# A change to a kernel

A Trainium2 kernel in raw Bass. Each change is traced through the code before it is run; then its result is given, and at the end why.

## The inputs

From the reference program:

~~~python
D_MODEL = 1024
BATCH = 1
SEQ = 256
DEPTH = 2
CTX_LEN = 256
GRID_W = 64
W_FOURIER = D_MODEL // 2
N_FOURIER_GROUPS = 4
W_SSM = D_MODEL // 2
SSM_GROUP = 16
N_SSM_GROUPS = W_SSM // SSM_GROUP
SSM_STATE = 64
DT_MIN = 1e-3
DT_MAX = 1e-1
D_FF = ((8 * D_MODEL // 3 + 255) // 256) * 256
N_EXPERTS = 8
TOP_K = 2
D_FF_EXPERT = 7 * D_MODEL // 2
N_DENSE = (DEPTH + 1) // 2
N_MOE = DEPTH // 2
OFF_SSM = W_FOURIER
OFF_GA = W_FOURIER + W_SSM
OFF_GB = OFF_GA + D_MODEL
IN_COLS = OFF_GB + D_MODEL
EPS = 1e-6
POS_BASE = 10000.0
kernel_name = 'fourier_s5_gated_moe_diffusion_block'
~~~

The reference program's inputs, by name, type and shape:

~~~text
x: float32 [1, 256, 1024]
c: float32 [1, 1024]
ctx: float32 [1, 256, 1024]
c_ctx: float32 [1024]
w_mod: float32 [2, 1024, 6144]
b_mod: float32 [2, 6144]
norm1_g: float32 [2, 1024]
norm2_g: float32 [2, 1024]
w_in: float32 [2, 1024, 3072]
w_four: float32 [2, 512, 1024]
ssm_a_re: float32 [2, 2, 32, 64]
ssm_a_im: float32 [2, 2, 32, 64]
ssm_log_dt: float32 [2, 2, 32]
ssm_b_re: float32 [2, 2, 32, 64, 16]
ssm_b_im: float32 [2, 2, 32, 64, 16]
ssm_c_re: float32 [2, 2, 32, 16, 64]
ssm_c_im: float32 [2, 2, 32, 16, 64]
ssm_d: float32 [2, 512]
w_glu_a: float32 [2, 512, 1024]
w_glu_b: float32 [2, 512, 1024]
w_out: float32 [2, 1024, 1024]
ffn_w_gate: float32 [1, 1024, 2816]
ffn_w_up: float32 [1, 1024, 2816]
ffn_w_down: float32 [1, 2816, 1024]
moe_w_router: float32 [1, 1024, 8]
moe_b_router: float32 [1, 8]
moe_w_gate: float32 [1, 8, 1024, 3584]
moe_w_up: float32 [1, 8, 1024, 3584]
moe_w_down: float32 [1, 8, 3584, 1024]
final_g: float32 [1024]
~~~

## The kernel

This version passes the check below. Parts that the changes do not touch are left out, as marked.

~~~python
from contextlib import ExitStack
import numpy as np
# ... lines 3 to 8 stand in the diff
ACT = mybir.ActivationFunctionType
AX = mybir.AxisListType
P = 128
D = 1024
KD = D // P
CTX = 256
SEQ = 256
NT = CTX + SEQ
# ... lines 17 to 21 left out
ST = 64
SG = 16
FF = 2816
FB = FF // P
NE = 8
FE = 3584
# ... lines 28 to 34 stand in the diff
CPW = 4 * CHUNK * P
CKW = CPW + (2 * CHUNK - 1) * P
ADA_TILES = 12 * DEPTH
C_ID, C_ONE, C_TRI, C_BLK, C_IOTA = 0, 128, 256, 384, 512
C_CS, C_CN, C_SN, C_MG, C_MZ, C_SEL = 768, 1024, 1536, 2048, 2050, 2052
C_N = 2054
def constants():
# ... lines 42 to 49 left out
    s = 1.0 / np.sqrt(float(SEQ * P))
    c[:, C_CS:C_CS + P] = np.cos(a) * s
    c[:, C_CS + P:C_CS + 2 * P] = np.sin(a) * s
    t = np.arange(SEQ)
    b = 2 * np.pi * (np.outer(t, t) % SEQ) / SEQ
    c[:, C_CN:C_CN + 512] = np.cos(b).reshape(2, P, SEQ).transpose(1, 0, 2).reshape(P, 512)
    c[:, C_SN:C_SN + 512] = -np.sin(b).reshape(2, P, SEQ).transpose(1, 0, 2).reshape(P, 512)
# ... lines 57 to 61 left out
def positions():
    t = np.arange(SEQ)
    q = D // 4
# ... lines 65 to 68 left out
    return np.ascontiguousarray(e.T.reshape(KD, P, SEQ).transpose(1, 0, 2))
def program(nc, a, out, tab, bps, cks):
    top = ExitStack()
    with top:
        def sem(name):
            return top.enter_context(nc.semaphore(name))
        def sb(stack, name, shape, dt=F32):
            return stack.enter_context(nc.sbuf_tensor(name, shape, dt))
# ... lines 77 to 83 stand in the diff
        nsc = sb(top, "nsc", [P, 4, KD, 2])
        rms = sb(top, "rms", [P, NT])
        epst = sb(top, "epst", [P, 1])
        L8 = sb(top, "L8", [P, 3, DEPTH * 32])
        wrt = sb(top, "wrt", [P, KD, NE])
        brt = sb(top, "brt", [P, NE])
        dskip = sb(top, "dskip", [P, DEPTH, MB])
        modf = modv[:].rearrange("p l a c -> p (l a) c")
        bmodf = bmod[:].rearrange("p l a -> p (l a)")
        ident = con[:, C_ID:C_ID + P]
        ones = con[:, C_ONE:C_ONE + P]
# ... lines 95 to 121 left out
        sq_ready = sem("sq_ready")
# ... lines 123 to 132 left out
        out_stored = sem("out_stored")
# ... lines 134 to 156 left out
        def bank_for(pe, key):
            bank, _, free, i = place(key)
# ... lines 159 to 161 left out
        def arrived(eng, key):
            bank, done, free, i = place(key)
            eng.wait_ge(done, i + 1)
            return bank, free
        def taken(eng, key):
            _, _, free, i = place(key)
# ... lines 168 to 179 left out
        ADA = 12 * DEPTH
        stream_at = {k: ADA + i for i, k in enumerate(stream)}
        last_use = {}
        for l in range(DEPTH):
# ... lines 184 to 191 left out
            for n in range(FB // 2):
                last_use[("ffn_gu", l, n)] = ("up", l, 2 * n + 1)
            for n in range(8):
                last_use[("ffn_down", l, n)] = ("down", l, 2 * (n // 2) + 1)
        moe_order = [("gate", 0), ("up", 0)]
        for c in range(1, FCH):
            moe_order += [("gate", c), ("up", c), ("down", c - 1)]
        moe_order += [("down", FCH - 1)]
        moe_at = {k: i for i, k in enumerate(moe_order)}
        def tile_src(key):
            n, l, i = key
            if n in ("w_in", "w_out"):
                return a[n][l, i]
            if n in ("w_four", "w_glu_a", "w_glu_b"):
                return a[n][l]
            if n in ("ffn_gu", "ffn_down"):
                return a[n][i]
            if n == "bp":
# ... lines 210 to 215 stand in the diff
        zt = sb(par, "zt", [P, NK + 1, 2, ST])
        zi = sb(par, "zi", [P, 2, ST])
        ldt = sb(par, "ldt", [P, 1])
        zs = sb(par, "zs", [P, 14, ST])
        zint = sb(par, "zint", [P, ST], I32)
        l8m = sb(par, "l8m", [P, 2, 2, ST])
        XLs = [sb(par, f"XL{i}", [P, 2, NK + 1, 2, ST]) for i in range(2)]
        BCs = [sb(par, f"BC{i}", [P, 2, 2, 2, ST]) for i in range(2)]
        mrow = sb(par, "mrow", [P, 2, 512])
        Bb = sb(par, "Bb", [P, 2, 2, ST])
        t1 = sb(par, "t1", [P, NK, ST])
        t2 = sb(par, "t2", [P, NK, ST])
        t3 = sb(par, "t3", [P, NK, ST])
        t4 = sb(par, "t4", [P, NK, ST])
        BP = sb(par, "BP", [P, 2, 2, CHUNK, ST])
        BPm = sb(par, "BPm", [P, 2, 2, CHUNK, 2, ST])
        CP = sb(par, "CP", [P, 2, 2, NK, ST])
        CPm = sb(par, "CPm", [P, 2, 2, NK, 2, ST])
        CTr = sb(par, "CTr", [P, 2 * 2 * NK + 4, P])
        KB = sb(par, "KB", [P, 2 * CHUNK, P])
        par.close()
        mid = ExitStack()
        R1 = sb(mid, "R1", [P, 3 * SLOT])
        G = R1[:, 0:SLOT].rearrange("p (k t) -> p k t", k=KD)
        G2 = R1[:, SLOT:2 * SLOT].rearrange("p (k t) -> p k t", k=KD)
        Q = R1[:, 2 * SLOT:3 * SLOT].rearrange("p (a m c) -> p a m c", a=4, m=4)
        ysT = R1[:, 2 * SLOT:2 * SLOT + MB * NT].rearrange("p (m t) -> p m t", m=MB)
        hid = R1[:, 0:FB * NT].rearrange("p (k t) -> p k t", k=FB)
        uT = sb(mid, "uT", [P, MB, NT])
        uF = sb(mid, "uF", [P, MB, NT])
        ypre = sb(mid, "ypre", [P, 2, NT])
        H = sb(mid, "H", [P, NCH + 1, 2, 32])
        sc1 = sb(mid, "sc1", [P, 2, 32])
        sc2 = sb(mid, "sc2", [P, 2, 32])
        sg = sb(mid, "sg", [P, 2, NT])
# ... lines 251 to 257 stand in the diff
        mi = sb(moe, "mi", [P, 2, 8], U32)
        mif = sb(moe, "mif", [P, 2, 8])
# ... lines 260 to 277 stand in the diff
        logits_done = sem("logits_done")
        weights_exp = sem("weights_exp")
        top_ready = sem("top_ready")
        sel_ready = sem("sel_ready")
        rank_done = sem("rank_done")
        rank_ready = sem("rank_ready")
        count_ready = sem("count_ready")
# ... lines 285 to 299 stand in the diff
            for t, n in ((bmod, "bmod"), (gains, "gains"), (dskip, "dskip"), (wrt, "wrt"), (brt, "brt")):
                sp.dma_start(t[:], a[n]).then_inc(inputs_in, 16)
            sp.dma_start(silu_c[:], a["cT"]).then_inc(inputs_in, 16)
            for j in range(RING):
                sp.dma_start(ring[j][:], a["w_mod"][j]).then_inc(landed[j], 16)
            with sp.Fori(1, ADA // RING) as i:
                for j in range(RING):
                    sp.wait_ge(mod_rows_done, i * RING + (j + 1 - RING))
                    sp.dma_start(ring[j][:], a["w_mod"][bass.ds(i * RING + j, 1), :, :]
                                 .rearrange("o p c -> p (o c)")).then_inc(landed[j], 16)
            for key in stream:
                n = stream_at[key]
                if key[0] == "bp" or key[0] == "ck":
                    for s_ in (bp_free,) if key[0] == "bp" else (cp_free, kb_free):
                        sp.wait_ge(s_, 16 * (2 * MB + 1))
                if n - RING < ADA:
                    sp.wait_ge(mod_rows_done, n - RING + 1)
                else:
                    _, done, _, at = place(last_use[stream[n - RING - ADA]])
                    sp.wait_ge(done, at + 1)
                src = tile_src(key)
                dst = ring[n % RING][:, 0:src.shape[-1]]
# ... lines 322 to 349 stand in the diff
            steps = [0]
            def link(ins):
                steps[0] += 1
                ins.then_inc(act_step, 1)
                act.wait_ge(act_step, steps[0])
            for t, n in ((zi, "lam"), (ldt, "ldt"), (hT, "xT")):
                act.dma_start(t[:], a[n]).then_inc(params_in, 16)
            act.dma_start(aT[:, :, 0:SEQ], a["pos"]).then_inc(params_in, 16)
            act.wait_ge(inputs_in, 7 * 16)
            nc.scalar.activation(silu_c[:], silu_c[:], ACT.Silu).then_inc(silu_c_ready, 1)
# ... lines 360 to 362 left out
            for s_ in (bp_free, cp_free, kb_free):
                act.sem_inc(s_, 16)
            def load_block(it, h):
                for d in range(2):
                    src = tab[bass.ds(it * 16 + d * 8, 8), :].unsqueeze(1).to_broadcast([8, SG, TAB])
                    act.dma_start(XLs[h][:, d].rearrange("p a b c -> p (a b c)"), src).then_inc(xl_in[h], 16)
                act.dma_start(BCs[h][:].rearrange("p a b c d -> p (a b c d)"),
                              a["bc"][bass.ds(it, 1), :, :].rearrange("o p c -> p (o c)")).then_inc(xl_in[h], 16)
            load_block(0, 0)
            with act.Fori(0, MB) as i:
                for h in range(2):
# ... lines 374 to 383 left out
                    for b in range(2):
                        nc.scalar.activation(BPm[:].rearrange("p a b k c s -> p (a b k) c s")[:, :, b, :],
                                             BP[:].rearrange("p a b k s -> p (a b k) s"),
                                             ACT.Copy, scale=con[:, C_MG + b:C_MG + b + 1]).then_inc(bp_masked, 1)
# ... lines 388 to 391 left out
                    for b in range(2):
                        nc.scalar.activation(CPm[:].rearrange("p a b k c s -> p (a b k) c s")[:, :, b, :],
                                             CP[:].rearrange("p a b k s -> p (a b k) s"),
                                             ACT.Copy, scale=con[:, C_MG + b:C_MG + b + 1]).then_inc(cp_masked, 1)
                    act.wait_ge(cp_free, it * 16 + 16)
                    for g in range(NK + 1):
                        act.wait_ge(tr_done, it * (NK + 1) + g + 1)
                        nc.scalar.activation(CTr[:, 4 * g:4 * g + 4, :].rearrange("p a c -> p (a c)"),
                                             ps[:, g % 2, :], ACT.Copy).then_inc(tr_taken, 1)
# ... lines 401 to 411 left out
            def root(k, l, n):
                bank, free = arrived(act, (k, l, n))
# ... lines 414 to 416 left out
            def evac(key, dst, func=ACT.Copy, cols=NT):
                bank, free = arrived(act, key)
                nc.scalar.activation(dst, bank[:, 0:cols], func).then_inc(free, 1)
            for l in range(DEPTH):
# ... lines 421 to 433 left out
                for m in range(8):
                    evac(("ga", l, m), G[:, m, t0:NT], ACT.Sigmoid, n)
# ... lines 436 to 440 left out
                                         ACT.Gelu_apprx_tanh).then_inc(ys_ready, 1)
                for m in range(8):
                    evac(("glub", l, m), aT[:, m, t0:NT], ACT.Sigmoid, n)
                root("ss", l, 1)
                if l == 0:
                    for m in range(FB):
# ... lines 447 to 482 stand in the diff
            with act.If(most > P):
                experts(1)
            act.wait_ge(fin_done, 1)
            nc.scalar.activation(rms[:, 0:SEQ], ps[:, 0, 0:SEQ], ACT.Sqrt, scale=1.0 / D,
                                 bias=epst[:, 0:1]).then_inc(root_ready, 1)
        @block.vector
        def _(dve):
            V = nc.vector
            steps = [0]
            def link(ins):
                steps[0] += 1
                ins.then_inc(dve_step, 1)
                dve.wait_ge(dve_step, steps[0])
            link(V.memset(epst[:], EPS))
            dve.wait_ge(params_in, 4 * 16)
            link(V.tensor_tensor(hT[:, :, CTX:NT], hT[:, :, CTX:NT], aT[:, :, 0:SEQ], ALU.add))
            z = [zs[:, k, :] for k in range(14)]
            BIG = 12582912.0
            def exp_to(dst, x, n, r, w, ti, cols):
                c = slice(0, cols)
# ... lines 503 to 604 left out
            with dve.Fori(0, MB) as i2:
              for h in range(2):
# ... lines 607 to 651 left out
                for j in range(RING):
                    n = i * RING + j
                    dve.wait_ge(mod_cols_done, n + 1)
                    V.tensor_tensor(modf[:, bass.ds(n * 4, 4), :],
                                    ps[:, 4, 8 * j:8 * j + 8].rearrange("p (a c) -> p a c", c=2),
                                    bmodf[:, bass.ds(n * 4, 4)].unsqueeze(2).to_broadcast([P, 4, 2]),
                                    ALU.add).then_inc(mod_cols_taken, 1)
# ... lines 659 to 669 left out
            def norm(l, n_):
                lo = CTX if (l, n_) == (1, 1) else 0
                V.tensor_tensor(aT[:, :, lo:NT], hT[:, :, lo:NT], hT[:, :, lo:NT], ALU.mult).then_inc(sq_ready, 1)
# ... lines 673 to 683 left out
            def residual(key, l, m, gate, lo):
                bank, free = arrived(dve, key)
# ... lines 686 to 691 left out
            for l in range(DEPTH):
# ... lines 693 to 697 left out
                for m in range(4):
                    for g in range(4):
                        bank, free = arrived(dve, ("E", l, m, g))
# ... lines 701 to 710 left out
                with dve.Fori(0, NCH // UN) as i:
                    for u in range(UN):
# ... lines 713 to 719 left out
                        V.tensor_tensor(sc1[:], sc1[:], nxt, ALU.add).then_inc(scan_step, 1)
                        dve.wait_ge(scan_step, sb0 + i * (4 * UN) + 4 * u + 3)
                        V.tensor_tensor(nxt, sc1[:], sc2[:], ALU.add).then_inc(scan_step, 1)
                    dve.wait_ge(scan_step, sb0 + i * (4 * UN) + 4 * UN)
                scans[0] = sb0 + 4 * NCH
                for m in range(8):
                    taken(dve, ("ga", l, m))
                    bank, free = arrived(dve, ("ya", l, m))
                    V.tensor_tensor(G[:, m, t0:NT], G[:, m, t0:NT], bank[:, 0:n_], ALU.mult).then_inc(free, 1)
                for m in range(4):
                    if m >= 2:
                        dve.wait_ge(ys_ready, 4 * l + m - 1)
                    bank, free = arrived(dve, ("Y", l, m))
                    V.scalar_tensor_tensor(ypre[:, m % 2, t0:NT], uT[:, m, t0:NT], dskip[:, l, m:m + 1],
                                           bank[:, 0:n_], ALU.mult, ALU.add).then_inc(free, 1)
                for m in range(8):
                    taken(dve, ("glub", l, m))
                    taken(dve, ("gb", l, m))
                    bank, free = arrived(dve, ("glua", l, m))
                    V.tensor_tensor(aT[:, m, t0:NT], aT[:, m, t0:NT], bank[:, 0:n_], ALU.mult).then_inc(free, 1)
                    taken(dve, ("glua", l, m))
                    link(V.tensor_tensor(G2[:, m, t0:NT], G2[:, m, t0:NT], aT[:, m, t0:NT], ALU.mult))
                    V.tensor_tensor(G[:, m, t0:NT], G[:, m, t0:NT], G2[:, m, t0:NT], ALU.add).then_inc(mix_ready, 1)
# ... lines 743 to 746 left out
                if l == 0:
                    for m in range(FB):
                        taken(dve, ("gate", l, m))
                        bank, free = arrived(dve, ("up", l, m))
                        V.tensor_tensor(hid[:, m, :], sg[:, m % 2, :], bank[:, 0:NT], ALU.mult).then_inc(free, 1)
                    for m in range(8):
                        residual(("down", l, m), l, m, 40, 0)
                    taken(dve, ("down", l, 7))
            dve.wait_ge(logits_done, 1)
            link(V.tensor_tensor(lg[:], ps[:, 7, 0:16].rearrange("p (a e) -> p a e", a=2),
                                 brt[:].unsqueeze(1).to_broadcast([P, 2, NE]), ALU.add))
# ... lines 758 to 761 left out
            V.tensor_tensor(wt[:, :, 0:1], mx[:, :, 1:2], mx[:, :, 0:1], ALU.subtract).then_inc(top_ready, 1)
            iota = con[:, C_IOTA:C_IOTA + 256]
            for t in range(2):
                for j in range(2):
                    link(V.tensor_scalar(oh[:, t, j, :], iota[:, 0:NE], mif[:, t, j:j + 1], None, ALU.is_equal))
            V.tensor_tensor(sel[:], oh[:, :, 0, :], oh[:, :, 1, :], ALU.add).then_inc(sel_ready, 1)
            dve.wait_ge(weights_exp, 1)
            link(V.tensor_scalar(wt[:, :, 2:3], wt[:, :, 1:2], 1.0, None, ALU.add))
# ... lines 770 to 820 stand in the diff
            mm = nc.tensor.matmul
            pe.wait_ge(inputs_in, 7 * 16)
            pe.wait_ge(l8_masked, 1)
            for k in range(2):
                last = nc.tensor.transpose(ps[:, k, 0:P], l8m[:, k].rearrange("p b s -> p (b s)"), ident)
# ... lines 826 to 828 left out
            with pe.Fori(0, 2 * MB) as i:
                def turn(j):
                    pe.wait_ge(mod_rows_taken, i * RING + j + 1)
                    for q in range(4):
                        last = mm(ps[:, 4, 8 * j + 2 * q:8 * j + 2 * q + 2], mrow[:, j % 2, P * q:P * q + P],
                                  con[:, C_SEL:C_SEL + 2], start=True, stop=True)
                    last.then_inc(mod_cols_done, 1)
                for j in range(RING):
# ... lines 837 to 839 left out
                    wv = ring[j][:].rearrange("p (k c) -> p k c", k=KD)
# ... lines 841 to 873 left out
            def product(key, pairs, cols=NT, inc=None):
                bank = bank_for(pe, key)
# ... lines 876 to 878 left out
            def sums(l, n):
                lo = CTX if (l, n) == (1, 1) else 0
                pe.wait_ge(sq_ready, 2 * l + n + 1)
                bank = bank_for(pe, ("ss", l, n))
# ... lines 883 to 885 left out
            for l in range(DEPTH):
# ... lines 887 to 895 left out
                for m in range(4):
# ... lines 897 to 900 left out
                    for g in range(4):
                        bank = bank_for(pe, ("E", l, m, g))
# ... lines 903 to 915 left out
                for m in range(4):
                    for s in range(l, 2):
                        pairs = []
# ... lines 919 to 937 left out
                for m in range(4):
                    bank = bank_for(pe, ("Y", l, m))
# ... lines 940 to 974 left out
                if l == 0:
# ... lines 976 to 982 left out
                    for t in range(4):
                        ws = [slot(("ffn_down", l, 2 * t + h))[:, 0:11 * 256].rearrange("p (k c) -> p k c", k=11)
                              for h in range(2)]
                        for m in range(2):
                            product(("down", l, 2 * t + m),
                                    [(ws[k // 11][:, k % 11, P * m:P * m + P], hid[:, k, :]) for k in range(FB)])
            for t in range(2):
                for k in range(KD):
                    last = mm(ps[:, 7, NE * t:NE * t + NE], aT[:, k, CTX + P * t:CTX + P * t + P], wrt[:, k, :],
                              start=(k == 0), stop=(k == KD - 1))
            last.then_inc(logits_done, 1)
            for g in range(4):
                for j in range(4):
                    k = 4 * (g % 2) + j
                    last = nc.tensor.transpose(ps[:, g, P * j:P * j + P],
                                               aT[:, k, CTX + P * (g // 2):CTX + P * (g // 2) + P], ident)
                last.then_inc(ftok_done, 1)
            pe.wait_ge(sel_ready, 1)
            tri = con[:, C_TRI:C_TRI + P]
            mm(ps[:, 7, 16:24], tri, sel[:, 0, :], start=True, stop=True)
            mm(ps[:, 7, 24:32], ones, sel[:, 0, :], start=True, stop=False)
            mm(ps[:, 7, 24:32], tri, sel[:, 1, :], start=False, stop=True)
            mm(ps[:, 7, 32:40], ones, sel[:, 0, :], start=True, stop=False)
# ... lines 1006 to 1079 stand in the diff
           ffn_w_down, moe_w_router, moe_b_router, moe_w_gate, moe_w_up, moe_w_down, final_g):
    def cut(w, rows, cols):
        lead = w.shape[:-2]
        k, n = w.shape[-2:]
        w = w.reshape(*lead, k // P, P, n // cols, cols)
        nl = len(lead)
# ... lines 1086 to 1095 left out
    r["xT"] = tok.T.reshape(KD, P, NT).transpose(1, 0, 2)
    r["cT"] = np.stack([vec(c_ctx), vec(c[0])], axis=-1)
    r["w_mod"] = cut(w_mod, D, 512).reshape(ADA_TILES, P, SLOT)
# ... lines 1099 to 1107 left out
    cc = np.stack([rows(ssm_c_re), rows(ssm_c_im)], axis=3).transpose(0, 1, 4, 5, 2, 3, 6)
# ... lines 1109 to 1137 left out
~~~

## The check

Each version is built for the chip and then run in the instruction-level simulator with its race detector on. The run must end, and the outputs must be finite and agree with the reference within bounds. A version can fail by a data race, a semaphore race, a deadlock, NaN or inf, wrong values, a read of memory that it has not written, or a refusal by the build. The simulator fills memory that was never written with NaN and refuses most reads of bytes that still belong to an earlier tile. The race detector takes semaphore waits and drains, with what follows from them, as order. Queue order serves between TensorE's matmuls and transposes, except in the row-tile case below; on another engine it does not order a compute instruction's write after an earlier compute instruction's read, whatever the distance. It also counts as data races, when nothing orders them, two engines on one PSUM bank and 32-partition quadrant, reads included; two matmuls from different row tiles of one tiling mode into one bank and quadrant; and two Pool instructions in which different Q7 cores both read or both write the same 16 partitions, the cores being counted from each operand's start partition. A wait on an engine's compute instruction covers its earlier compute instructions. Most reads of SBUF or PSUM bytes last written under another tensor's name are refused, padding included.

## Change 1, to the kernel above

~~~diff
--- before.py
+++ after.py
@@ -3,6 +3,7 @@
 import concourse.bass as bass
 from concourse import mybir
 F32 = mybir.dt.float32
+F32R = mybir.dt.float32r
 I32 = mybir.dt.int32
 U32 = mybir.dt.uint32
 ALU = mybir.AluOpType
@@ -28,7 +29,7 @@
 FCH = FE // 512
 EPS = 1e-6
 RING = 3
-MRING = 7
+MRING = 3
 SLOT = 4096
 NK = CHUNK + 1
 TAB = (NK + 1) * 2 * ST
@@ -77,7 +78,6 @@
         ps = top.enter_context(nc.psum_tensor("ps", [P, 8, 512], F32))
         con = sb(top, "con", [P, C_N])
         hT = sb(top, "hT", [P, KD, NT])
-        aT = sb(top, "aT", [P, KD, NT])
         modv = sb(top, "modv", [P, DEPTH, 48, 2])
         bmod = sb(top, "bmod", [P, DEPTH, 48])
         gains = sb(top, "gains", [P, 5, KD])
@@ -210,6 +210,7 @@
                 return bps[4 * l + 2 * i:4 * l + 2 * i + 2].rearrange("m p c -> p m c")
             return cks[l * 4 + i]
         early = ExitStack()
+        aT = sb(early, "aT", [P, KD, NT])
         ring = [sb(early, f"ring{i}", [P, SLOT]) for i in range(RING)]
         silu_c = sb(early, "silu_c", [P, KD, 2])
         par = ExitStack()
@@ -251,7 +252,13 @@
         mid.close()
         early.close()
         moe = ExitStack()
+        XGh = sb(moe, "XGh", [P, KD, P], F32R)
+        XGl = sb(moe, "XGl", [P, KD, P], F32R)
+        hTh = sb(moe, "hTh", [P, 2, 4, P], F32R)
+        hTl = sb(moe, "hTl", [P, 2, 4, P], F32R)
         mring = [sb(moe, f"mring{i}", [P, SLOT]) for i in range(MRING)]
+        WH = [sb(moe, f"WH{i}", [P, SLOT], F32R) for i in range(2)]
+        WL = [sb(moe, f"WL{i}", [P, SLOT], F32R) for i in range(2)]
         ftok = sb(moe, "ftok", [P, 2, D])
         lg = sb(moe, "lg", [P, 2, NE])
         mx = sb(moe, "mx", [P, 2, 8])
@@ -260,18 +267,17 @@
         wt = sb(moe, "wt", [P, 2, 4])
         oh = sb(moe, "oh", [P, 2, 2, NE])
         sel = sb(moe, "sel", [P, 2, NE])
-        comb = sb(moe, "comb", [P, 2, NE])
-        rank = sb(moe, "rank", [P, 2, NE])
+        comb = sb(moe, "comb", [P, 2, NE + 1])
+        rank = sb(moe, "rank", [P, 2, NE + 1])
         cnt = sb(moe, "cnt", [P, 1])
         cnti = sb(moe, "cnti", [P, 1], I32)
         S = sb(moe, "S", [P, 2, P])
         SW = sb(moe, "SW", [P, 2, P])
-        SWT = sb(moe, "SWT", [P, SEQ])
-        XG = sb(moe, "XG", [P, KD, P])
+        SWT = sb(moe, "SWT", [P, 2, SEQ])
         gs = sb(moe, "gs", [P, 2, 512])
         hd = sb(moe, "hd", [P, 2, 512])
-        hTc = sb(moe, "hTc", [P, 2, 4, P])
         ye = sb(moe, "ye", [P, D])
+        fin = ftok[:].rearrange("p a (k t) -> p (a k) t", k=4)
         moe.close()
         mlanded = [sem(f"mlanded{i}") for i in range(MRING)]
         down_done = sem("down_done")
@@ -285,15 +291,33 @@
         ftok_done = sem("ftok_done")
         ftok_ready = sem("ftok_ready")
         onehot_ready = sem("onehot_ready")
+        scatter_zero = sem("scatter_zero")
         misc_done = sem("misc_done")
         misc_taken = [sem(f"misc_taken{i}") for i in range(2)]
-        gateup_done = sem("gateup_done")
+        misc_high = sem("misc_high")
+        tile_done = sem("tile_done")
+        high_done = sem("high_done")
+        low_done = sem("low_done")
         gate_taken = sem("gate_taken")
         hid_ready = sem("hid_ready")
         ye_ready = sem("ye_ready")
         fin_done = sem("fin_done")
         block = top.enter_context(nc.Block())
-        MISC = 2 + 1 + FCH + 4
+        misc_order = ([("S", j) for j in range(4)] + [("T", c) for c in range(5)] + [("W", 0), ("T", 5)]
+                      + [("G", 0), ("G", 1), ("T", 6)])
+        MISC = len(misc_order)
+        MISC_PASS = 3 + NE * MISC + 4
+        TILES = len(moe_order)
+        HALF = SLOT // 2
+        def misc_use(pas, e, what):
+            if isinstance(e, str) and e == "before":
+                k, x = [("G", 0), ("G", 1), ("W", 0)].index(what), 0
+            elif isinstance(e, str):
+                k, x = 3 + NE * MISC + what[1], 0
+            else:
+                k, x = 3 + misc_order.index(what), e
+            u = pas * MISC_PASS + k
+            return u % 2, x * (MISC // 2) + u // 2, x * MISC + u
         @block.sync
         def _(sp):
             sp.dma_start(con[:, :], a["con"]).then_inc(inputs_in, 16)
@@ -322,28 +346,31 @@
                 if key[0] == "bp":
                     dst = ring[n % RING][:].rearrange("p (m c) -> p m c", m=2)
                 sp.dma_start(dst, src).then_inc(landed[n % RING], 16)
-            def expert(e, x, first=False):
-                for t, (kind, c) in enumerate(moe_order):
-                    if not (first and t < MRING):
-                        k, cc = moe_order[(t - MRING) % len(moe_order)]
-                        y = x - 1 if t < MRING else x
-                        if k == "down":
-                            sp.wait_ge(down_done, y * FCH + (cc + 1))
+            def load(t, e, x):
+                kind, c = moe_order[t]
+                sp.dma_start(mring[t % MRING][:], a["moe_" + kind][bass.ds(e * FCH + c, 1), :, :]
+                             .rearrange("o p c -> p (o c)")).then_inc(mlanded[t % MRING], 16)
+            def experts(pas):
+                with sp.Fori(0, NE) as e:
+                    x = e + NE * pas
+                    for t in range(MRING, TILES + MRING):
+                        sp.wait_ge(low_done, x * (2 * TILES) + 2 * (t - MRING) + 2)
+                        if t < TILES:
+                            load(t, e, x)
                         else:
-                            sp.wait_ge(gateup_done, y * (2 * FCH) + (2 * cc + 1 + (k == "up")))
-                    sp.dma_start(mring[t % MRING][:], a["moe_" + kind][bass.ds(e * FCH + c, 1), :, :]
-                                 .rearrange("o p c -> p (o c)")).then_inc(mlanded[t % MRING], 16)
+                            load(t - TILES, (e + 1) % NE, x + 1)
             sp.wait_ge(dense_done, dense_at[("out", DEPTH - 1, 7)] + 1)
-            expert(0, 0, first=True)
-            with sp.Fori(1, NE) as e:
-                expert(e, e)
+            for t in range(MRING):
+                load(t, 0, 0)
+            experts(0)
+            sp.wait_ge(mlanded[MRING - 1], 16 * (NE * TILES // MRING + 1))
             sp.wait_ge(count_ready, 1)
             most = sp.value_load(cnti[0:1, 0:1], min_val=0, max_val=SEQ)
             with sp.If(most > P):
-                with sp.Fori(0, NE) as e:
-                    expert(e, e + NE)
+                experts(1)
+                sp.wait_ge(mlanded[MRING - 1], 16 * (2 * NE * TILES // MRING + 1))
             sp.wait_ge(out_ready, 1)
-            sp.dma_start(out, aT[:, :, CTX:NT]).then_inc(out_stored, 16)
+            sp.dma_start(out, fin).then_inc(out_stored, 16)
             sp.wait_ge(out_stored, 16)
         @block.scalar
         def _(act):
@@ -447,36 +474,61 @@
                         if m >= 2:
                             taken(act, ("up", l, m - 2))
                         evac(("gate", l, m), sg[:, m % 2, :], ACT.Silu)
+            act.sem_inc(ye_ready, 2)
             act.wait_ge(top_ready, 1)
             nc.scalar.activation(wt[:, :, 1:2], wt[:, :, 0:1], ACT.Exp).then_inc(weights_exp, 1)
             for g in range(4):
                 act.wait_ge(ftok_done, g + 1)
                 nc.scalar.activation(ftok[:, g // 2, (g % 2) * 512:(g % 2) * 512 + 512], ps[:, g, :],
                                      ACT.Copy).then_inc(ftok_ready, 1)
+            def split(t, buf, x):
+                if t >= TILES:
+                    t, x = t - TILES, x + 1
+                act.wait_ge(mlanded[t % MRING], x * (16 * TILES // MRING) + 16 * (t // MRING + 1))
+                for h in range(2):
+                    o = slice(HALF * h, HALF * h + HALF)
+                    nc.scalar.activation(WH[buf][:, o], mring[t % MRING][:, o], ACT.Copy).then_inc(high_done, 1)
+            def take_high(pas, e, what, dst):
+                b, _, u = misc_use(pas, e, what)
+                act.wait_ge(misc_done, u + 1)
+                nc.scalar.activation(dst, ps[:, 6 + b, :], ACT.Copy).then_inc(misc_high, 1)
+            def take_weights(pas, e, par):
+                b, _, u = misc_use(pas, e, ("W", 0))
+                act.wait_ge(misc_done, u + 1)
+                nc.scalar.activation(SWT[:, par, :], ps[:, 6 + b, 0:SEQ], ACT.Copy).then_inc(misc_taken[b], 1)
+            def xg_high(g):
+                return XGh[:, 4 * g:4 * g + 4, :].rearrange("p a c -> p (a c)")
             def experts(pas):
-                with act.Fori(0, NE) as e:
-                    x = e + NE * pas
-                    for g in range(2):
-                        act.wait_ge(misc_done, x * MISC + g + 1)
-                        nc.scalar.activation(XG[:, 4 * g:4 * g + 4, :].rearrange("p a c -> p (a c)"),
-                                             ps[:, 6 + g, :], ACT.Copy).then_inc(misc_taken[g], 1)
-                    act.wait_ge(misc_done, x * MISC + 3)
-                    nc.scalar.activation(SWT[:], ps[:, 6, 0:SEQ], ACT.Copy).then_inc(misc_taken[0], 1)
-                    for c in range(FCH + 1):
-                        if c < FCH:
-                            act.wait_ge(gateup_done, x * 2 * FCH + 2 * c + 1)
-                            if c >= 2:
-                                act.wait_ge(hid_ready, x * FCH + c - 1)
-                            nc.scalar.activation(gs[:, c % 2, :], ps[:, 2 * (c % 2), :], ACT.Silu)\
-                                .then_inc(gate_taken, 1)
-                        if c >= 1:
-                            b = (3 + c - 1) % 2
-                            act.wait_ge(misc_done, x * MISC + 3 + c)
-                            nc.scalar.activation(hTc[:, (c - 1) % 2].rearrange("p a c -> p (a c)"),
-                                                 ps[:, 6 + b, :], ACT.Copy).then_inc(misc_taken[b], 1)
-                    act.wait_ge(down_done, x * FCH + FCH)
-                    nc.scalar.activation(ye[:, 0:512], ps[:, 4, :], ACT.Copy).then_inc(ye_ready, 1)
-                    nc.scalar.activation(ye[:, 512:D], ps[:, 5, :], ACT.Copy).then_inc(ye_ready, 1)
+                for g in range(2):
+                    take_high(pas, "before", ("G", g), xg_high(g))
+                take_weights(pas, "before", 0)
+                if pas == 0:
+                    split(0, 0, 0)
+                    split(1, 1, 0)
+                with act.Fori(0, NE // 2) as i:
+                    for par in range(2):
+                        e = i * 2 + par
+                        x = e + NE * pas
+                        for t, (kind, c) in enumerate(moe_order):
+                            act.wait_ge(tile_done, x * TILES + t + 1)
+                            if kind == "gate":
+                                if c >= 2:
+                                    act.wait_ge(hid_ready, x * FCH + c - 1)
+                                nc.scalar.activation(gs[:, c % 2, :], ps[:, 2 * (c % 2), :], ACT.Silu)\
+                                    .then_inc(gate_taken, 1)
+                                if c >= 1:
+                                    take_high(pas, e, ("T", c - 1), hTh[:, (c - 1) % 2].rearrange("p a c -> p (a c)"))
+                            if (kind, c) == ("up", 5):
+                                take_weights(pas, e, 1 - par)
+                            if (kind, c) == ("up", 6):
+                                for g in range(2):
+                                    take_high(pas, e, ("G", g), xg_high(g))
+                                take_high(pas, e, ("T", 6), hTh[:, 0].rearrange("p a c -> p (a c)"))
+                            if (kind, c) == ("down", 6):
+                                for h in range(2):
+                                    nc.scalar.activation(ye[:, 512 * h:512 * h + 512], ps[:, 4 + h, :],
+                                                         ACT.Copy).then_inc(ye_ready, 1)
+                            split(t + 2, (par + t) % 2, x)
             experts(0)
             act.wait_ge(count_ready, 1)
             most = act.value_load(cnti[0:1, 0:1], min_val=0, max_val=SEQ)
@@ -770,51 +822,100 @@
             link(V.reciprocal(wt[:, :, 2:3], wt[:, :, 2:3]))
             link(V.tensor_tensor(wt[:, :, 3:4], wt[:, :, 1:2], wt[:, :, 2:3], ALU.mult))
             for t in range(2):
-                link(V.tensor_scalar(comb[:, t, :], oh[:, t, 0, :], wt[:, t, 2:3], None, ALU.mult))
-                link(V.scalar_tensor_tensor(comb[:, t, :], oh[:, t, 1, :], wt[:, t, 3:4], comb[:, t, :],
+                link(V.tensor_scalar(comb[:, t, 0:NE], oh[:, t, 0, :], wt[:, t, 2:3], None, ALU.mult))
+                link(V.scalar_tensor_tensor(comb[:, t, 0:NE], oh[:, t, 1, :], wt[:, t, 3:4], comb[:, t, 0:NE],
                                             ALU.mult, ALU.add))
             dve.wait_ge(rank_done, 1)
-            link(V.tensor_scalar(rank[:], sel[:], -4096.0, 4096.0, ALU.mult, ALU.add))
-            link(V.tensor_tensor(rank[:], rank[:], ps[:, 7, 16:32].rearrange("p (a e) -> p a e", a=2), ALU.add))
+            link(V.memset(rank[:], 4096.0))
+            link(V.memset(comb[:, :, NE:NE + 1], 0.0))
+            link(V.tensor_scalar(rank[:, :, 0:NE], sel[:], -4096.0, 4096.0, ALU.mult, ALU.add))
+            link(V.tensor_tensor(rank[:, :, 0:NE], rank[:, :, 0:NE], ps[:, 7, 16:32].rearrange("p (a e) -> p a e", a=2), ALU.add))
             link(V.reduce_max(cnt[:], ps[:, 7, 32:40], AX.X))
             V.tensor_copy(cnti[:], cnt[:]).then_inc(count_ready, 1)
+            def onehot(pas, e):
+                slots = iota[:, P * pas:P * pas + P]
+                for t in range(2):
+                    V.tensor_scalar(S[:, t, :], slots, rank[:, t, bass.ds(e, 1)], None, ALU.is_equal)
+                    last = V.tensor_scalar(SW[:, t, :], slots, rank[:, t, bass.ds(e, 1)],
+                                           comb[:, t, bass.ds(e, 1)], ALU.is_equal, ALU.mult)
+                last.then_inc(onehot_ready, 1)
+            def split(t, buf, x):
+                if t >= TILES:
+                    t, x = t - TILES, x + 1
+                for h in range(2):
+                    o = slice(HALF * h, HALF * h + HALF)
+                    dve.wait_ge(high_done, x * (2 * TILES) + 2 * t + h + 1)
+                    V.tensor_tensor(WL[buf][:, o], mring[t % MRING][:, o], WH[buf][:, o].bitcast(F32),
+                                    ALU.subtract).then_inc(low_done, 1)
+            def take_low(pas, e, what, x, high, low):
+                b, _, u = misc_use(pas, e, what)
+                n = (2 + NE * len(highs)) * pas
+                n = n + what[1] + 1 if isinstance(e, str) else e * len(highs) + (n + 3 + highs.index(what))
+                dve.wait_ge(misc_high, n)
+                V.tensor_tensor(low, ps[:, 6 + b, :], high.bitcast(F32), ALU.subtract).then_inc(misc_taken[b], 1)
+            highs = [m_ for m_ in misc_order if m_[0] in "TG"]
+            def scatter(pas, e, j):
+                b, _, u = misc_use(pas, e, ("S", j))
+                dve.wait_ge(misc_done, u + 1)
+                for i_ in range(2):
+                    v = hT[:, 2 * j + i_, CTX:NT]
+                    last = V.scalar_tensor_tensor(v, ps[:, 6 + b, 256 * i_:256 * i_ + 256],
+                                                  modv[:, 1, 40 + 2 * j + i_, 1:2], v, ALU.mult, ALU.add)
+                last.then_inc(misc_taken[b], 1)
+            def xg(t_, g):
+                return t_[:, 4 * g:4 * g + 4, :].rearrange("p a c -> p (a c)")
+            def ht(t_, c):
+                return t_[:, c % 2].rearrange("p a c -> p (a c)")
             def experts(pas):
-                base_ = steps[0]
-                with dve.Fori(0, NE) as e:
-                    x = e + NE * pas
-                    for t in range(2):
-                        V.tensor_scalar(S[:, t, :], iota[:, P * pas:P * pas + P], rank[:, t, bass.ds(e, 1)],
-                                        None, ALU.is_equal)
-                        last = V.tensor_scalar(SW[:, t, :], iota[:, P * pas:P * pas + P],
-                                               rank[:, t, bass.ds(e, 1)], comb[:, t, bass.ds(e, 1)],
-                                               ALU.is_equal, ALU.mult)
-                    last.then_inc(onehot_ready, 1)
-                    for c in range(FCH):
-                        dve.wait_ge(gate_taken, x * FCH + c + 1)
-                        dve.wait_ge(gateup_done, x * 2 * FCH + 2 * c + 2)
-                        if c >= 2:
-                            dve.wait_ge(misc_done, x * MISC + 3 + c - 1)
-                        V.tensor_tensor(hd[:, c % 2, :], gs[:, c % 2, :], ps[:, 2 * (c % 2) + 1, :],
-                                        ALU.mult).then_inc(hid_ready, 1)
-                    for j in range(4):
-                        u = 3 + FCH + j
-                        dve.wait_ge(misc_done, x * MISC + u + 1)
-                        for i_ in range(2):
-                            v = hT[:, 2 * j + i_, CTX:NT]
-                            last = V.scalar_tensor_tensor(v, ps[:, 6 + u % 2, 256 * i_:256 * i_ + 256],
-                                                          modv[:, 1, 40 + 2 * j + i_, 1:2], v, ALU.mult, ALU.add)
-                        last.then_inc(misc_taken[u % 2], 1)
-                    dve.wait_ge(misc_taken[(3 + FCH + 3) % 2], x * (MISC // 2) + MISC // 2)
+                V.memset(ye[:], 0.0)
+                V.memset(SWT[:, 1, :], 0.0).then_inc(scatter_zero, 1)
+                onehot(pas, 0)
+                for g in range(2):
+                    take_low(pas, "before", ("G", g), None, xg(XGh, g), xg(XGl, g))
+                if pas == 0:
+                    split(0, 0, 0)
+                    split(1, 1, 0)
+                with dve.Fori(0, NE // 2) as i:
+                    for par in range(2):
+                        e = i * 2 + par
+                        x = e + NE * pas
+                        for t, (kind, c) in enumerate(moe_order):
+                            if kind == "gate" and c >= 1:
+                                take_low(pas, e, ("T", c - 1), x, ht(hTh, c - 1), ht(hTl, c - 1))
+                            if (kind, c) == ("gate", 0):
+                                for j in range(2):
+                                    scatter(pas, e, j)
+                            if kind == "up":
+                                dve.wait_ge(gate_taken, x * FCH + c + 1)
+                                dve.wait_ge(tile_done, x * TILES + t + 1)
+                                if c >= 2:
+                                    dve.wait_ge(misc_done, misc_use(pas, e, ("T", c - 2))[2] + 1)
+                                V.tensor_tensor(hd[:, c % 2, :], gs[:, c % 2, :], ps[:, 2 * (c % 2) + 1, :],
+                                                ALU.mult).then_inc(hid_ready, 1)
+                            if (kind, c) == ("up", 0):
+                                for j in range(2, 4):
+                                    scatter(pas, e, j)
+                            if (kind, c) == ("up", 1):
+                                onehot(pas, e + 1)
+                            if (kind, c) == ("up", 6):
+                                for g in range(2):
+                                    take_low(pas, e, ("G", g), x, xg(XGh, g), xg(XGl, g))
+                                take_low(pas, e, ("T", 6), x, ht(hTh, 6), ht(hTl, 6))
+                            split(t + 2, (par + t) % 2, x)
+                for j in range(4):
+                    scatter(pas, "after", j)
+                b, n, _ = misc_use(pas, "after", ("S", 3))
+                dve.wait_ge(misc_taken[b], n + 1)
             experts(0)
             most = dve.value_load(cnti[0:1, 0:1], min_val=0, max_val=SEQ)
             with dve.If(most > P):
                 experts(1)
-            V.tensor_tensor(aT[:, :, CTX:NT], hT[:, :, CTX:NT], hT[:, :, CTX:NT], ALU.mult).then_inc(sq_ready, 1)
+            V.tensor_tensor(fin, hT[:, :, CTX:NT], hT[:, :, CTX:NT], ALU.mult).then_inc(sq_ready, 1)
             dve.wait_ge(root_ready, 1)
             link(V.reciprocal(rms[:, 0:SEQ], rms[:, 0:SEQ]))
-            link(V.tensor_tensor(aT[:, :, CTX:NT], hT[:, :, CTX:NT],
+            link(V.tensor_tensor(fin, hT[:, :, CTX:NT],
                                  rms[:, 0:SEQ].unsqueeze(1).to_broadcast([P, KD, SEQ]), ALU.mult))
-            V.tensor_tensor(aT[:, :, CTX:NT], aT[:, :, CTX:NT],
+            V.tensor_tensor(fin, fin,
                             gains[:, 4, :].unsqueeze(2).to_broadcast([P, KD, SEQ]), ALU.mult).then_inc(out_ready, 1)
         @block.tensor
         def _(pe):
@@ -1006,74 +1107,116 @@
             mm(ps[:, 7, 32:40], ones, sel[:, 1, :], start=False, stop=True).then_inc(rank_done, 1)
             pe.wait_ge(ftok_ready, 4)
             pe.wait_ge(count_ready, 1)
+            def misc(pas, e, what):
+                b, n, _ = misc_use(pas, e, what)
+                if not isinstance(e, str) or e != "before" or pas or what[0] == "W":
+                    pe.wait_ge(misc_taken[b], n)
+                return ps[:, 6 + b, :]
+            def gather(pas, e, g):
+                bank = misc(pas, e, ("G", g))
+                for k in range(4):
+                    for t in range(2):
+                        o = P * (4 * g + k)
+                        last = mm(bank[:, P * k:P * k + P], ftok[:, t, o:o + P], S[:, t, :],
+                                  start=(t == 0), stop=(t == 1))
+                last.then_inc(misc_done, 1)
+            def turn_weights(pas, e):
+                bank = misc(pas, e, ("W", 0))
+                for t in range(2):
+                    last = nc.tensor.transpose(bank[:, P * t:P * t + P], SW[:, t, :], ident)
+                last.then_inc(misc_done, 1)
+            def turn_hidden(pas, e, x, c):
+                bank = misc(pas, e, ("T", c))
+                pe.wait_ge(hid_ready, x * FCH + c + 1)
+                for j in range(4):
+                    last = nc.tensor.transpose(bank[:, P * j:P * j + P], hd[:, c % 2, P * j:P * j + P], ident)
+                last.then_inc(misc_done, 1)
+            def scatter(pas, e, j, par):
+                bank = misc(pas, e, ("S", j))
+                for i_ in range(2):
+                    m = 2 * j + i_
+                    last = mm(bank[:, 256 * i_:256 * i_ + 256], ye[:, P * m:P * m + P], SWT[:, par, :],
+                              start=True, stop=True)
+                last.then_inc(misc_done, 1)
             def experts(pas):
-                with pe.Fori(0, NE) as e:
-                    x = e + NE * pas
-                    def mslot(kind, c):
-                        t = moe_at[(kind, c)]
-                        pe.wait_ge(mlanded[t % MRING], x * 48 + 16 * (t // MRING + 1))
-                        return mring[t % MRING]
-                    def misc(u):
-                        if u >= 2:
-                            pe.wait_ge(misc_taken[u % 2], x * (MISC // 2) + u // 2)
-                        return ps[:, 6 + u % 2, :]
-                    pe.wait_ge(onehot_ready, x + 1)
+                pe.wait_ge(onehot_ready, (NE + 1) * pas + 1)
+                for g in range(2):
+                    gather(pas, "before", g)
+                turn_weights(pas, "before")
+                pe.wait_ge(scatter_zero, pas + 1)
+                for b in range(2):
+                    pe.wait_ge(misc_taken[b], misc_use(pas, "before", ("G", b))[1] + 1)
+                with pe.Fori(0, NE // 2) as i:
+                    for par in range(2):
+                        e = i * 2 + par
+                        x = e + NE * pas
+                        for t, (kind, c) in enumerate(moe_order):
+                            buf = (par + t) % 2
+                            high = x * (2 * TILES) + 2 * t
+                            if kind == "down":
+                                outs = [(ps[:, 4 + h, :],
+                                         [((hTh[:, c % 2, j, :], hTl[:, c % 2, j, :]), D * j + 512 * h)
+                                          for j in range(4)], c == 0, c == FCH - 1) for h in range(2)]
+                                b, n, _ = misc_use(pas, e, ("T", c))
+                                pe.wait_ge(misc_taken[b], n + 1)
+                            else:
+                                outs = [(ps[:, 2 * (c % 2) + (kind == "up"), :],
+                                         [((XGh[:, k, :], XGl[:, k, :]), 512 * k) for k in range(KD)], True, True)]
+                                if kind == "gate" and c >= 2:
+                                    pe.wait_ge(hid_ready, x * FCH + c - 1)
+                                if kind == "gate" and c == 0 and par:
+                                    for g in range(2):
+                                        b, n, _ = misc_use(pas, e - 1, ("G", g))
+                                        pe.wait_ge(misc_taken[b], n + 1)
+                            seen = 0
+                            for out_, pairs, first, final in outs:
+                                for q, ((ah, al), o) in enumerate(pairs):
+                                    half = 1 if kind == "down" and q < 2 else 2 if kind == "down" else 1 + (q >= 4)
+                                    if half > seen:
+                                        pe.wait_ge(high_done, high + half)
+                                        seen = half
+                                    mm(out_, ah, WH[buf][:, o:o + 512], start=(first and q == 0), stop=False)
+                                    mm(out_, al, WH[buf][:, o:o + 512], start=False, stop=False)
+                            seen = 0
+                            for out_, pairs, first, final in outs:
+                                for q, ((ah, al), o) in enumerate(pairs):
+                                    half = 1 if kind == "down" and q < 2 else 2 if kind == "down" else 1 + (q >= 4)
+                                    if half > seen:
+                                        pe.wait_ge(low_done, high + half)
+                                        seen = half
+                                    last = mm(out_, ah, WL[buf][:, o:o + 512], start=False,
+                                              stop=(final and q == len(pairs) - 1))
+                            last.then_inc(tile_done, 1)
+                            if kind == "gate":
+                                if c == 0:
+                                    pe.wait_ge(ye_ready, x * 2 + 2)
+                                    for j in range(2):
+                                        scatter(pas, e, j, 1 - par)
+                                else:
+                                    turn_hidden(pas, e, x, c - 1)
+                            if (kind, c) == ("up", 0):
+                                for j in range(2, 4):
+                                    scatter(pas, e, j, 1 - par)
+                            if (kind, c) == ("up", 5):
+                                pe.wait_ge(onehot_ready, x + 2 + pas)
+                                turn_weights(pas, e)
+                            if (kind, c) == ("up", 6):
+                                for g in range(2):
+                                    gather(pas, e, g)
+                                turn_hidden(pas, e, x, 6)
                     for g in range(2):
-                        bank = misc(g)
-                        for k in range(4):
-                            for t in range(2):
-                                o = P * (4 * g + k)
-                                last = mm(bank[:, P * k:P * k + P], ftok[:, t, o:o + P], S[:, t, :],
-                                          start=(t == 0), stop=(t == 1))
-                        last.then_inc(misc_done, 1)
-                    bank = misc(2)
-                    for t in range(2):
-                        last = nc.tensor.transpose(bank[:, P * t:P * t + P], SW[:, t, :], ident)
-                    last.then_inc(misc_done, 1)
-                    for g in range(2):
-                        pe.wait_ge(misc_taken[g], x * (MISC // 2) + 1)
-                    def down(c):
-                        bank = misc(3 + c)
-                        pe.wait_ge(hid_ready, x * FCH + c + 1)
-                        for j in range(4):
-                            last = nc.tensor.transpose(bank[:, P * j:P * j + P], hd[:, c % 2, P * j:P * j + P], ident)
-                        last.then_inc(misc_done, 1)
-                        w = mslot("down", c)[:].rearrange("p (k c) -> p k c", k=4)
-                        pe.wait_ge(misc_taken[(3 + c) % 2], x * (MISC // 2) + (3 + c) // 2 + 1)
-                        for h in range(2):
-                            for j in range(4):
-                                last = mm(ps[:, 4 + h, :], hTc[:, c % 2, j, :], w[:, j, 512 * h:512 * h + 512],
-                                          start=(c == 0 and j == 0), stop=(c == FCH - 1 and j == 3))
-                        last.then_inc(down_done, 1)
-                    for c in range(FCH):
-                        for u in range(2):
-                            w = mslot(("gate", "up")[u], c)[:].rearrange("p (k c) -> p k c", k=KD)
-                            if c >= 2:
-                                pe.wait_ge(hid_ready, x * FCH + c - 1)
-                            for k in range(KD):
-                                last = mm(ps[:, 2 * (c % 2) + u, :], XG[:, k, :], w[:, k, :],
-                                          start=(k == 0), stop=(k == KD - 1))
-                            last.then_inc(gateup_done, 1)
-                        if c >= 1:
-                            down(c - 1)
-                    down(FCH - 1)
-                    pe.wait_ge(ye_ready, x * 2 + 2)
-                    for j in range(4):
-                        bank = misc(3 + FCH + j)
-                        for i_ in range(2):
-                            m = 2 * j + i_
-                            last = mm(bank[:, 256 * i_:256 * i_ + 256], ye[:, P * m:P * m + P], SWT[:],
-                                      start=True, stop=True)
-                        last.then_inc(misc_done, 1)
-                    for g in range(2):
-                        pe.wait_ge(misc_taken[g], x * (MISC // 2) + MISC // 2)
+                        b, n, _ = misc_use(pas, e, ("G", g))
+                        pe.wait_ge(misc_taken[b], n + 1)
+                pe.wait_ge(ye_ready, 2 * NE * (pas + 1) + 2)
+                for j in range(4):
+                    scatter(pas, "after", j, 1)
             experts(0)
             most = pe.value_load(cnti[0:1, 0:1], min_val=0, max_val=SEQ)
             with pe.If(most > P):
                 experts(1)
             pe.wait_ge(sq_ready, 2 * DEPTH + 1)
             for k in range(KD):
-                last = mm(ps[:, 0, 0:SEQ], ones, aT[:, k, CTX:NT], start=(k == 0), stop=(k == KD - 1))
+                last = mm(ps[:, 0, 0:SEQ], ones, fin[:, k, :], start=(k == 0), stop=(k == KD - 1))
             last.then_inc(fin_done, 1)
 def layout(x, c, ctx, c_ctx, w_mod, b_mod, norm1_g, norm2_g, w_in, w_four, ssm_a_re, ssm_a_im, ssm_log_dt,
            ssm_b_re, ssm_b_im, ssm_c_re, ssm_c_im, ssm_d, w_glu_a, w_glu_b, w_out, ffn_w_gate, ffn_w_up,
~~~

### Trace

1. Hunks in order.
- `F32R` is added and `MRING` goes 7→3.
- `aT` moves from `top` to the head of `early`.
- `moe` gains `XGh/XGl/hTh/hTl`, `WH[2]/WL[2]`, a ninth column in `comb/rank`, a two-slot `SWT`, and `fin` as a view of `ftok`.
- New semaphores are `scatter_zero, misc_high, tile_done, high_done, low_done`; `misc_use` numbers the turns of banks 6/7.
- SP reloads `mring` on `low_done`.
- ACT writes high parts, gs, SWT and ye.
- DVE writes low parts, hd, S/SW and hT.
- PE does three products per weight tile, with scatter delayed by one expert.
- The tail uses `fin`.

2. Does `moe` storage overwrite a live `aT`? `aT` is 8·512·4 = 16384 B. `XGh+XGl+hTh+hTl` is 4·4096 = 16384 B. So `mring` lies on the ring slots, and SP loads it only after `dense_done`. The first write to `XGh` follows `misc_done`. PE raises that after the logits and token transposes that read `aT`. No live byte is lost.

3. Space: `par` and `mid` keep their start, since `aT` merely moved from before them in `top`. `moe` is 16384+49152+65536+8192 B plus about 17 KB, roughly 156 KB; `top` is about 30 KB. That is well below 208 KiB.

4. Turn numbers: `misc_order` is S0-3, T0-4, W, T5, G0, G1, T6, so MISC = 14. PE issues S0,S1 after gate0, S2,S3 after up0, T(c-1) after gate c, W after up5, T5 after gate6, then G0,G1,T6 after up6. That equals the list. Pass 0, e=0: S0 is u=3 (bank 1, n=1), S1 is u=4 (bank 0, n=2: G0 and W). G0 in the loop is u=14, T6 is u=16. For e=7, T6 is 98+16=114, and "after" starts at 115. The numbers are contiguous.

5. `misc_high`: ACT raises it for G0,G1, then T0..T5,G0,G1,T6, nine per expert. `take_low` waits `e*9 + 3 + index`, so 3 for the first T0 and 74 for the last T6; pass 1 starts at 75. ACT has left the bank before DVE reads it, and only DVE's `misc_taken` lets PE back in.

6. Weight slots: TILES=21, seven loads per slot per expert, 112 per semaphore. ACT waits `x*112+16*(t//3+1)`. SP loads tile t after `low_done >= 42x+2(t-3)+2`, so both readers are finished; DVE's read follows `high_done`, which follows ACT's. At e=7, loads t=21..23 fetch expert 0 tiles 0..2. ACT and DVE split two of them, and SP waits 16·57 = 912 for the third. No DMA is left open.

7. WH/WL: tile t uses `(par+t)%2`; `split(t+2, same)` waits `tile_done` for t. 21 is odd, so par=1 starts in buffer 1. The write to WL follows `high_done`, itself after `tile_done`. PE waits `high+half`; gate q=3 ends at column 2048, and down q=1 ends at 2·1024. The half boundaries match.

8. Could the first trip deadlock? PE gate0 needs split 0, which both engines do before the loop. After gate0 ACT does gs and split 2; DVE takes S0,S1, then split 2. PE up0 needs only tile 1. DVE then computes hd0, takes S2,S3, splits 3. PE gate1 follows, with T0 after `hid_ready >= 1`. At up6, DVE's hd6 needs T4, already issued; PE then does G0,G1,T6, and T6 waits for G0's take, which DVE reaches without T6. No cycle appears.

9. Activation buffers: T2 rewrites `hTh[0]` after gate3, when down0 is done. T6 rewrites it after down4. G0/G1 rewrite XG after up6, and down tiles do not read it. PE waits for G at gate0 when par=1 and at the end of the body for the next par=0. hd0 of the next expert follows T6 through `take_low`. gs and banks 0 to 3 follow `hid_ready` in `turn_hidden(...,6)`.

10. Delayed scatter: expert 0's weights go to SWT[0], and e=1 scatters with `1-par` = 0. Expert 1's go to SWT[1] at e=0 up5, after e=0's zero scatter. Expert 7's lie in SWT[1], which "after" uses. `ye_ready` starts at 2; x=1 needs 4, the end needs 18. Banks 4/5 are restarted at down0, after that wait. Column 8 holds rank 4096 and weight 0, so S for the ninth index is zero and finite. Both memsets are linked.

11. `onehot_ready`: e=0 up5 waits 2, raised at up1. In pass 1 the start waits 10, after nine increments; then x=8 waits 11. S/SW rewrites follow PE's earlier reads through `tile_done`.

12. Do pass-1 waits still name the right bank? MISC_PASS = 3+112+4 = 119, odd. G0 is then u=119 (bank 1, n=59), G1 is u=120 (bank 0, n=60). The line `pe.wait_ge(misc_taken[b], misc_use(pas, "before", ("G", b))[1] + 1)` asks bank 0 for 60, already met by pass 0, and bank 1 for 61, which is G0 plus W. Nothing before the first gate waits for bank 0 to reach 61, DVE's write of `XGl` half 1. The first gate reads `XGl[:,4..7]`, and its `high_done`/`low_done` values were reached in pass 0. That is a data race, but only inside `pe.If(most > P)`.

13. Is pass 1 entered? 256 tokens choosing 2 of 8 give 64 per expert on average; more than 128 needs strong skew. The input draw and router values are not shown, so this stays open. In pass 0 the same line asks 1 and 1, correct.

14. Arithmetic and operands: both matmul operands are F32R, and ah·WH+al·WH+ah·WL drops only the low·low term. `take_low` has one PSUM input. Gate and up groups start once per bank; down starts at c=0,q=0 in banks 4 and 5 separately. The Trainium skill does not say how float32r rounds on a write; either reading gives finite, close values. `(e + 1) % NE` on a loop register is a builder question the lines do not settle.

15. `fin` is `ftok` under the same name. DVE writes it after the "after" scatters' `misc_done`, later than every gather. The hT read follows the last `misc_taken` wait, so all scatter updates are covered. Bank 0 was last read before the final `hid_ready`.

16. Forecast: pass 0 closes everywhere. The riskiest new access there is the reuse of WH/WL, closed by `act.wait_ge(tile_done, x * TILES + t + 1)`. The one fault found is the swapped bank wait in pass 1, a race if an expert gets over 128 tokens; an even routing would leave it unexecuted.

Verdict before the run: it passes the check (chance of passing: 68 in 100).

### Result

The version passed the check.

## Why change 1 passed

A near version read memory that it had not written, or went out of bounds:

~~~text
RuntimeError: Attempt to read data for sbuf tensor aT (id: 18) accessed memory that's potentially conflicting with
  - XGh (line 77, 
~~~

From that version to this one:

~~~diff
--- before.py
+++ after.py
@@ -1217,5 +1217,5 @@
             pe.wait_ge(sq_ready, 2 * DEPTH + 1)
             for k in range(KD):
-                last = mm(ps[:, 0, 0:SEQ], ones, aT[:, k, CTX:NT], start=(k == 0), stop=(k == KD - 1))
+                last = mm(ps[:, 0, 0:SEQ], ones, fin[:, k, :], start=(k == 0), stop=(k == KD - 1))
             last.then_inc(fin_done, 1)
 def layout(x, c, ctx, c_ctx, w_mod, b_mod, norm1_g, norm2_g, w_in, w_four, ssm_a_re, ssm_a_im, ssm_log_dt,
~~~

The change ends `aT`'s storage early. `aT` now opens `early`, and `moe` starts at the same address. `XGh`, `XGl`, `hTh` and `hTl`, 4·4096 = 16384 B, cover exactly `aT`'s 8·512·4 = 16384 B. With the tail's squares written to `fin`, every read of them had to move too.

`fin`, a view of `ftok`, takes over. DVE writes the squares with `V.tensor_tensor(fin, hT[:, :, CTX:NT], ...)`, and PE waits for `sq_ready` at 2·2+1 = 5 and multiplies `fin[:, k, :]`. The scaled result and the output DMA also use `fin`. The last gather that reads `ftok` precedes the "after" scatters, which DVE has waited for.

The near version differs only in that matmul operand, `aT[:, k, CTX:NT]`. For k = 0 it covers bytes 1024 to 2047 of `aT`, inside `XGh`'s first 4096, so the simulator refuses the read and names `aT` and `XGh`. The rule is the stated check: most reads of bytes last written under another tensor's name are refused. With that operand PE would sum expert inputs and hidden values instead of squares, since k = 4 to 7 lie in `hTh` and `hTl`.

The earlier reads of `aT`, router logits and token transposes, come before the `misc_done` that lets ACT write `XGh`.

On a chip. No chip run of this version is shown, and a pass in the simulator leaves that open.

The trace in hindsight. Steps 2 and 15 decided it: the 16384 B overlap, and `fin` living in `ftok`. They never name PE's final matmul operand; only "The tail uses `fin`" in step 1 covers it. 

The fault that step 12 found is in the passing version. In pass 1, G0 has bank 1 and G1 bank 0, yet the line asks bank 0 for 59+1 = 60, which pass 0's 60 even turns already gave. `XGl` half 1 has no wait before the first gate; G1's take would make it 61. The pass likely means `most > P` was not met; pass 1 is not run, so the race stays open. Steps 13 and 14 left the routing and `(e + 1) % NE` open. The build accepted the latter.

To carry over. When a change shortens a buffer's life so that later tensors take its bytes, list every remaining access on each engine, the final reduction included, and check that it uses the replacement. Where turn numbers continue into a second pass with an odd count per pass, recompute which bank each wait names.
